# A change to a kernel

A Trainium2 kernel in raw Bass. Each change is traced through the code before it is run; then its result is given, and at the end why.

## The inputs

From the reference program:

~~~python
D_MODEL = 1024
BATCH = 1
SEQ = 512
DEPTH = 2
GRID_W = 64
CTX_LEN = 256
D_MIX = D_MODEL
BRANCH_W = D_MIX // 2
A_HEADS = 8
A_QK = BRANCH_W // (2 * A_HEADS)
A_V = 2 * A_QK
CONV_W = 3
C_HEADS = 8
C_HEAD_DIM = BRANCH_W // C_HEADS
NA_KH = 8
NA_KW = 16
D_GROUPS = 8
D_GROUP_W = BRANCH_W // D_GROUPS
Q_BLOCK = 128
ROPE_BASE = 10000.0
EPS = 1e-6
N_EVEN = (DEPTH + 1) // 2
N_ODD = DEPTH // 2
EVEN_IN = 8 * BRANCH_W
ODD_IN = 6 * BRANCH_W
N_MIXERS = 2
N_ATTN_LAYERS = (DEPTH + 1) // 2
N_SGU_LAYERS = DEPTH // 2
N_HEADS = 16
N_KV_HEADS = 4
HEAD_DIM = 64
Q_PER_KV = N_HEADS // N_KV_HEADS
WINDOW = 128
BLOCK = 128
Q_DIM = N_HEADS * HEAD_DIM
KV_DIM = N_KV_HEADS * HEAD_DIM
QKV_DIM = Q_DIM + 2 * KV_DIM
ALIBI_MAX_BIAS = 8.0
CHUNK = 128
SGU_HALF = 3 * D_MODEL
N_SGU_GROUPS = 8
SGU_GROUP_DIM = SGU_HALF // N_SGU_GROUPS
D_FF = 2816
CONV_WIDTH = 3
_drawn_inputs = setup_inputs
def setup_inputs(seed=0):
    out = dict(first_inputs(seed))
    for name, value in second_inputs(seed + 1).items():
        if name != "x":
            out[name + "_2"] = value
    return out
def setup_inputs(seed=0):
    import zlib
    import numpy as np
    out = dict(_drawn_inputs(seed))
    spreads = {}
    factors = {'lam_a': 8.0,
     'rpb_c': 6.061,
     'sgu_ln_g_2': 4.099,
     'sgu_ln_b_2': 8.0,
     'sgu_b_s_2': 2.931,
     'ffn_conv_b_2': 3.935}
    for name, (base, spread) in spreads.items():
        noise = np.random.default_rng([zlib.crc32(name.encode()), seed]).standard_normal(out[name].shape)
        drawn = base * np.exp(spread * noise) if base else spread * noise
        out[name] = __import__('jax').numpy.asarray(drawn.astype(out[name].dtype))
    for name, factor in factors.items():
        out[name] = (out[name] * factor).astype(out[name].dtype)
    return out
~~~

## The kernel

This version passes the check below. Parts that the changes do not touch are left out, as marked.

~~~python
import math
from contextlib import ExitStack
import numpy as np
import concourse.bass as bass
from concourse import mybir
from concourse.alu_op_type import AluOpType as ALU
ACT = mybir.ActivationFunctionType
AX = mybir.AxisListType.X
F32 = mybir.dt.float32
F32R = mybir.dt.float32r
ds = bass.ds
P = 128
D = 1024
KT = D // P
TX, TC = 512, 256
TA = TX + TC
WORK = 32768
RING = 3
A_HEADS, A_QK = 8, 32
# ... lines 20 to 26 left out
EPS = 1e-6
# ... lines 28 to 30 left out
def _params():
    at = 0
# ... lines 33 to 47 left out
FIRST, WIDTH_OF = {}, []
# ... lines 49 to 52 left out
def build_kernel(nc, dram, out):
    with ExitStack() as ctx:
# ... lines 55 to 61 left out
        whi = sb("whi", [P, RING, 2048])
        ring_at = (nc.sbuf_base + 31) // 32 * 32
        raw = sb("raw", [P, RING, 2048])
        wlo = nc.alloc_sbuf_tensor_at("wlo", [P, RING, 2048], F32, offset=ring_at)
        mats = sb("mats", [P, 4, P])
        ident, ones, blk, rot = (mats[:, i, :] for i in range(4))
        wave = sb("wave", [P, 2, 512])
# ... lines 69 to 73 left out
        root = sb("root", [P, 6])
# ... lines 75 to 77 left out
        eps = sb("eps", [P, 1])
        bq8 = sb("bq8", [P, 8])
        lam4 = sb("lam4", [P, 4])
# ... lines 81 to 84 left out
        hroot = nc.alloc_sbuf_tensor_at("hroot", [P, 4, 6, 2], F32, offset=temp_at + 4 * 1600)
# ... lines 86 to 91 left out
        stat = sb("stat", [P, 96])
        ps = ctx.enter_context(nc.psum_tensor("ps", [P, 8, 512], F32))
        def place(name, at, shape, dtype=F32):
            return nc.alloc_sbuf_tensor_at(name, [P, *shape], dtype, offset=work_at + 4 * at)
        def parts(name, at, shape):
            return place(name, at, shape, F32R)
        def par(name, i, n=1):
            return pc[:, ds(PARAMS[name][0] + i, n)]
        h1hi, h1lo = parts("h1hi", 0, [KT, TA]), parts("h1lo", 6144, [KT, TA])
        cx = place("ctx", 12288, [KT, TC])
        A0 = 14336
# ... lines 103 to 108 stand in the diff
        sgb = place("sgb", A0 + 17000, [TA])
        y1, y1c = place("y1", A0, [KT, TX]), place("y1c", A0 + 16384, [KT, TC])
        mod_w = [place("mod_w0", 0, [6, 2048]), place("mod_w1", A0, [6, 2048])]
# ... lines 112 to 118 stand in the diff
        oq, ok = place("oq", A0, [4, TX]), place("ok", A0 + 2048, [4, TA])
        ov = place("ov", A0 + 5120, [6, 512])
        ogn, ogd, oud, oot = (place(k, A0 + 8192 + i * 2048, [4, TX]) for i, k in enumerate(("ogn", "ogd", "oud", "oot")))
        o1hi, o1lo = parts("o1hi", 0, [KT, TX]), parts("o1lo", 4096, [KT, TX])
        dft = place("dft", 0, [2, 4, TX])
        four = place("four", 4096, [4, 1024])
        bias_t = [place(f"bias_t{i}", 10240 + i * 960, [15, 64]) for i in range(2)]
        h2hi, h2lo = parts("h2hi", 0, [KT, TX]), parts("h2lo", 4096, [KT, TX])
        y2, ywo = place("y2", 0, [KT, TX]), place("ywo", 8192, [KT, TX])
# ... lines 128 to 136 left out
        ESTK, OSTK, SSTK = ([(FIRST[k] + 1 + i) % RING for i in range(2)] for k in ("out0", "out1", "wo"))
        sq = [temp[:, i * TA:(i + 1) * TA] for i in range(2)]
        acc = temp[:, 2 * TA:3 * TA]
# ... lines 140 to 142 left out
        rx, rc, sums = ps[:, 7, :], ps[:, 6, TC:2 * TC], ps[:, 6, 48:54]
# ... lines 144 to 147 left out
        panel_done = sem("panel_done")
        params_in, consts_in, x_in, out_done = sem("params_in"), sem("consts_in"), sem("x_in"), sem("out_done")
# ... lines 150 to 155 left out
        NORM = {k: i for i, k in enumerate(NORMS)}
# ... lines 157 to 170 left out
        n_hi = {k: sem(f"{k}_hi") for k in NORMS if "pre" in k}
        n_ok = {k: sem(f"{k}_done") for k in NORMS}
        e_free, zed, cb_in, sg_in, b_free = (sem(n) for n in ("e_free", "z_made", "cb_copied",
                                                              "gate_b_made", "b_made"))
        rot_mm, rot_done = sem("rotated"), sem("rope_done")
# ... lines 176 to 183 stand in the diff
        o_free = sem("odd_free")
        fo = {k: sem(f"fourier_{k}") for k in ("const", "half", "copied", "full", "out")}
        y_free = {k: sem(f"{k}_free") for k in ("out0", "out1", "wo", "ffn0_out", "sgu_out", "ffn1_out")}
        v_free, kdup = sem("v_copied"), sem("k_doubled")
        alibi_ready, dist_in = sem("alibi_ready"), sem("dist_in")
        swa_even = sem("swa_even_heads")
        sa = {k: sem(f"swa_{k}") for k in ("scores", "negmax", "exp", "probs", "transposed",
                                           "copied", "pv", "out", "hi", "lo", "mixed")}
        ff = [{k: sem(f"ffn{i}_{k}") for k in ("scaled", "tap", "taps", "gelu", "gated")} for i in range(2)]
# ... lines 193 to 201 stand in the diff
            sp.dma_start(x[:], dram["xT"]).then_inc(x_in, 16)
            sp.dma_start(cx[:], dram["ctxT"]).then_inc(x_in, 16)
            sp.dma_start(mats[:], dram["mats"]).then_inc(params_in, 16)
            def load(phase, k, n):
                if n >= RING:
                    sp.wait_ge(panel_done, n - RING + 1)
                sp.dma_start(raw[:, n % RING, 0:WIDTH_OF[n]], dram[phase][k, :, :])\
# ... lines 209 to 218 left out
            sp.dma_start(wave[:], dram["wave"]).then_inc(consts_in, 16)
            sp.dma_start(small[:], dram["dft64"]).then_inc(consts_in, 16)
            sp.dma_start(mask64[:], dram["mask64"]).then_inc(consts_in, 16)
            for e in range(2, 16):
                load("even", e, e)
                if e in MOD1_AFTER:
                    m = MOD1_AFTER.index(e)
                    if m:
                        sp.wait_ge(mod_used, 12 + m)
                    sp.dma_start(mraw[:], dram["mod1"][m, :, :]).then_inc(mod1_in, 16)
            sp.wait_ge(mod_used, 24)
            sp.dma_start(wst[:], dram["wsT"]).then_inc(late_in, 16)
            sp.dma_start(bsb[:], dram["bs"]).then_inc(late_in, 16)
            for phase, count, width in PHASES[1:]:
                p0 = FIRST[phase]
# ... lines 234 to 240 stand in the diff
                        sp.wait_ge(sa["scores"], 16)
                    load(phase, k, n)
            for kt in range(KT):
                sp.wait_ge(n_ok["ffnpost1"], kt + 1)
                sp.dma_start(out[:, kt, :], x[:, kt, :]).then_inc(out_done, 16)
            sp.wait_ge(out_done, 16 * KT)
        @block.tensor
        def _(pe):
            def r(ap):
                return ap.bitcast(F32R)
# ... lines 251 to 262 left out
            def feature_panel(n, banks, cbank, hi, lo, kts=range(KT)):
# ... lines 264 to 269 left out
                last.then_inc(panel_done, 1)
            def paced_panel(n, banks, cbank, hi, lo, parts_made, kts=range(KT)):
# ... lines 272 to 281 left out
                last.then_inc(panel_done, 1)
            def paced_pair(n, hi, lo, parts_made):
                pe.wait_ge(split_done, n + 2)
                for kt in range(KT):
                    pe.wait_ge(parts_made, kt + 1)
                    for i in range(2):
                        for j in range(2):
                            last = x_part(n + i, 2 * i + j, j, kt, hi, lo, kt == 0, kt == KT - 1)
                        if kt == KT - 1:
                            last.then_inc(panel_done, 1)
# ... lines 292 to 327 left out
            def mod_columns(layer, k):
                pe.wait_ge(mod_rows, 12 * layer + k + 1)
                for j in range(2):
                    at = 64 * layer + 4 * k + 2 * j
# ... lines 332 to 346 left out
            def sums_added(key):
# ... lines 348 to 350 left out
                column_sums(sq[1], range(4), False, True).then_inc(n_mm, 1)
            def spread(key, tiles):
# ... lines 353 to 357 left out
            def ctx_sums(i):
# ... lines 359 to 361 left out
                column_sums(sq[1], range(4, 6), False, True).then_inc(c_mm, 1)
# ... lines 363 to 368 left out
            def transposed(o, in_):
                return pe.transpose(o, in_, ident)
# ... lines 371 to 381 left out
            def even_panel(e):
                s = e % 2
                if e in (4, 6, 8):
                    pe.wait_ge(e_free, e)
                elif e >= 10:
                    pe.wait_ge((zed, b_free)[s], (e - 8) // 2)
                elif e in (2, 3):
                    pe.wait_ge(e_free, e - 1)
                if e in (4, 5):
                    token_panel(e, 3 * s, 6, h1hi, h1lo)
                elif e == 0:
# ... lines 393 to 395 left out
            even_panel(0)
            even_panel(1)
            pe.wait_ge(mod_ready, 2)
            for k in range(8, 12):
# ... lines 400 to 411 stand in the diff
            def stacked_product(o, slot, q_at, width, k_at, n):
# ... lines 413 to 470 stand in the diff
                    last = pe.matmul(ps[:, 4, 16 * t + 2 * c:16 * t + 2 * c + 2], sq[t % 2][:, c * P:(c + 1) * P],
                                     blk[:, 0:P:64], start=True, stop=True)
                last.then_inc(ea["sums"], 1)
            for t in range(4):
                pe.wait_ge(ea["inverse"], t + 1)
                if t >= 2:
                    pe.wait_ge(ea["normed"], t - 1)
# ... lines 478 to 482 left out
                last.then_inc(ea["spread"], 1)
# ... lines 484 to 519 left out
            last.then_inc(panel_done, 1)
# ... lines 521 to 618 left out
            def swa_scores(u):
# ... lines 620 to 622 left out
                k0 = 0 if n else P
# ... lines 624 to 727 left out
        def _(act):
            order = [0, 0]
            def step(ins):
                order[1] += 1
                ins.then_inc(act_order, 1)
                act.wait_ge(act_order, order[0] + order[1])
            def tell(ins, done, value):
                ins.then_inc(done, 1)
                act.wait_ge(done, value)
            def copy(o, in_, func=ACT.Identity, **kw):
                return act.activation(o, in_, func, **kw)
# ... lines 739 to 753 left out
            def norm_root(key, tiles=range(4)):
                act.wait_ge(n_mm, 2 * NORM[key] + 1)
                tell(copy(root[:, tiles[0]:tiles[-1] + 1], sums[:, tiles[0]:tiles[-1] + 1], ACT.Sqrt, bias=eps[:, 0:1],
                          scale=1.0 / D), n_rt, 2 * NORM[key] + 1)
# ... lines 758 to 760 left out
            def hi_parts(key, hi, layer, ctx_too):
                for kt in range(KT):
                    full = sq[kt % 2]
# ... lines 764 to 767 left out
            def scaled_parts(key, after, gain):
                for kt in range(KT):
                    act.wait_ge(n_ok[after], kt + 1)
                    copy(h2hi[:, kt, :], x[:, kt, :], scale=gain(kt)).then_inc(n_hi[key], 1)
# ... lines 772 to 776 left out
            def mod_row(layer, k):
# ... lines 778 to 781 left out
                copy(rows[k % 2], mod_bank(layer, k)).then_inc(mod_rows, 1)
# ... lines 783 to 797 left out
            def features_out(n, s, o, co, func=ACT.Identity, scale=1.0):
                act.wait_ge(panel_done, n + 1)
                step(copy(co, ps[:, 4 + s, :].rearrange("p (j n) -> p j n", j=2), func, scale=scale))
                return copy(o, ps[:, 2 * s:2 * s + 2, :], func, scale=scale)
            for e in range(8):
                s = e % 2
                if e // 2 == 2:
                    act.wait_ge(panel_done, e + 1)
# ... lines 806 to 818 left out
            for j in range(4):
                e = 8 + 2 * j
                act.wait_ge(panel_done, e + 1)
                step(copy(eob[:, j, TX:TA], ps[:, 4, 0:TC]))
                tell(copy(eob[:, j, 0:TX], ps[:, 0, :]), cb_in, j + 1)
                mod_row(1, MOD1_AFTER.index(e))
                act.wait_ge(panel_done, e + 2)
                if j:
                    act.wait_ge(b_free, j)
# ... lines 828 to 899 stand in the diff
                    n, s = FIRST[phase] + k, k % 2
                    act.wait_ge(panel_done, n + 1)
                    for j in range(2):
                        kw = dict(bias=par(bias, 2 * k + j)) if bias else {}
                        square(norm, 2 * k + j, ps[:, 2 * s + j, :], **kw)
                    if bias:
                        step(copy(dst[:, 2 * k, 0:TX], ps[:, 2 * s, :], bias=par(bias, 2 * k)))
                        last = copy(dst[:, 2 * k + 1, 0:TX], ps[:, 2 * s + 1, :], bias=par(bias, 2 * k + 1))
# ... lines 908 to 911 left out
            for k in range(4):
                n, s = FIRST["out0"] + k, k % 2
                if k < 3:
                    act.wait_ge(panel_done, n + 1)
# ... lines 916 to 919 left out
                if k == 3:
                    copy(y1[:, 6:8, 0:TX], ps[:, 2:4, :]).then_inc(y_free["out0"], 1)
                    norm_root("post0")
                    act.wait_ge(panel_done, n + 1)
# ... lines 924 to 934 left out
            def odd_out(k):
                b, s = k // 2, k % 2
                act.wait_ge(panel_done, FIRST["odd"] + k + 1)
                if b == 3:
                    at = (2, 5)[s]
                    last = copy(ov[:, :, s * 256:(s + 1) * 256].rearrange("p (b t) n -> p b t n", t=2),
                                ps[:, at:at + 3, :].rearrange("p b (t n) -> p b t n", t=2))
                else:
                    at = ((0, 2), (4, 0), (2, 0), None, (0, 2), (4, 0))[b][s]
# ... lines 944 to 988 left out
            def odd_exp(u):
# ... lines 990 to 992 left out
                scr = ps[:, 2 * (u % 2):2 * (u % 2) + 2, :].rearrange("p b n -> p (b n)")
                act.activation(oprob[u % 4][:, :], scr[:, 0:TA], ACT.Exp, bias=stat[:, 8 + u % 4:9 + u % 4],
                               accum_out=stat[:, 16 + u % 4:17 + u % 4]).then_inc(oa["exp"], 1)
# ... lines 996 to 1022 left out
            for k in range(5):
                act.wait_ge(q_scaled, k + 1)
                dst = sq8[:, 2 * k:2 * k + 2, :] if k < 4 else sk2[:]
                for j in range(2):
                    ins = copy(dst[:, j, :], dst[:, j, :],
                               bias=bq8[:, 2 * k + j:2 * k + j + 1] if k < 4 else par("b_qkv", 8 + j),
                               scale=0.125 if k < 4 else 1.0)
# ... lines 1030 to 1034 left out
            def swa_exp(u):
                k0 = 0 if u % 4 else P
# ... lines 1037 to 1040 left out
                for q in range(4):
                    act.activation(
                        sprob[u % 4][:, q, k0:256],
                        ps[:, 2 * (u % 2) + q // 2, q % 2 * 256 + k0:q % 2 * 256 + 256], ACT.Exp,
                        bias=stat[:, 32 + o + q:33 + o + q], accum_out=stat[:, 48 + o + q:49 + o + q])\
                        .then_inc(sa["exp"], 1)
                copy(stat[:, 64 + o:68 + o], stat[:, 64 + o:68 + o], ACT.Exp).then_inc(sa["exp"], 1)
            def swa_copy(u):
# ... lines 1049 to 1051 left out
                k0 = 0 if u % 4 else 1
# ... lines 1053 to 1064 left out
            def swa_hi(g):
# ... lines 1066 to 1068 left out
                for half in range(2):
                    r0 = 64 * half
# ... lines 1071 to 1140 left out
        def _(dve):
            order = [0, 0]
            def step(ins):
                order[1] += 1
                ins.then_inc(dve_order, 1)
                dve.wait_ge(dve_order, order[0] + order[1])
            def tell(ins, done, value):
                ins.then_inc(done, 1)
                dve.wait_ge(done, value)
            def split_at(n):
                if n < N_PANELS:
                    slot, width = n % RING, WIDTH_OF[n]
# ... lines 1153 to 1175 left out
            def pre_norm(key, ctx_too, hi, lo, mul, shift):
                dve.wait_ge(n_mm, 2 * NORM[key] + 2)
                per = 2 if ctx_too else 1
                def low(kt):
                    full = sq[kt % 2]
# ... lines 1181 to 1187 left out
                for kt in range(KT):
                    full = sq[kt % 2]
# ... lines 1190 to 1216 left out
            def normed(key, y, kt, mul):
# ... lines 1218 to 1220 left out
            def post_norm(key, y, copied, mul):
                norm_inverse(key)
                dve.wait_ge(y_free[copied], KT if y is y2 else 4)
# ... lines 1224 to 1226 left out
            def post_then_scaled(post, y, copied, mul, pre, gain):
# ... lines 1228 to 1233 left out
                dve.wait_ge(y_free[copied], KT if y is y2 else 4)
# ... lines 1235 to 1251 left out
            def modulation(layer, a, b, count):
                cols = ps[:, 6, 64 * layer:64 * layer + 48].rearrange("p (k c) -> p k c", c=2)
# ... lines 1254 to 1265 left out
            input_scale(0)
            pre_norm("pre0", True, h1hi, h1lo, lambda kt, c: amul[:, kt, c:c + 1],
                     lambda kt, c: modc[0][:, kt, c:c + 1])
            for n in range(2, 4):
                split_at(n)
# ... lines 1271 to 1284 stand in the diff
                step(dve.tensor_scalar(ycv[:, 0:769], zpad[:, 1:770], cw[1], None, ALU.mult))
                for a in (0, 2):
                    step(dve.scalar_tensor_tensor(out=ycv[:, 0:769], in0=zpad[:, a:a + 769], scalar=cw[a],
                                                  in1=ycv[:, 0:769], op0=ALU.mult, op1=ALU.add))
                dve.wait_ge(sg_in, j + 1)
                step(dve.tensor_tensor(sgb[:, TX:TA], sgb[:, TX:TA], ps[:, 5, 0:TC], ALU.mult))
# ... lines 1291 to 1350 stand in the diff
                dve.tensor_copy(hwide[:, t, :, :].rearrange("p c (a n) -> p c a n", a=2),
                                hroot[:, t, :, :].unsqueeze(3).broadcast_to([P, 6, 2, 64])).then_inc(ea["inverse"], 1)
            for t in range(2, 4):
                split_tensor(h1hi, h1lo, np.s_[:, 4 + t, :], eob[:, t, :], ea["mixed"], t + 1)
            for t in range(4):
                dve.wait_ge(ea["spread"], t + 1)
# ... lines 1357 to 1360 left out
                split_tensor(h1hi, h1lo, np.s_[:, t, :], ega[:, t, :], ea["mixed"], t + 5)
# ... lines 1362 to 1396 left out
            dve.wait_ge(panel_done, FIRST["odd"] + 12)
            step(dve.memset(sq[0], 0.0))
            for s in range(2):
                other = 64 - 64 * s
                dve.tensor_copy(wlo[other:other + 64, OSTK[s], TA:2 * TA].bitcast(F32R), sq[0][other:other + 64, :])\
                    .then_inc(oa["zeroed"], 1)
            for f in range(4):
                dve.wait_ge(fo["full"], f + 1)
                tell(dve.tensor_tensor(ogd[:, f, :], ogd[:, f, :], ps[:, 4 + f, :], ALU.mult), fo["out"], f + 1)
            def odd_max(u):
# ... lines 1407 to 1413 left out
                scr = ps[:, b:b + 2, :].rearrange("p b n -> p (b n)")
# ... lines 1415 to 1429 left out
                split_tensor(o1hi, o1lo, np.s_[:, 4 + t, :], ogd[:, t, :], oa["mixed"], t + 1)
            for t in range(4):
                step(dve.tensor_tensor(oot[:, t, :], oot[:, t, :], ogn[:, t, :], ALU.mult))
                split_tensor(o1hi, o1lo, np.s_[:, t, :], oot[:, t, :], oa["mixed"], t + 5)
# ... lines 1434 to 1461 left out
            def swa_max(u):
                g, n = u // 4, u % 4
                k0 = 0 if n else P
                o = 4 * (u % 4)
                dve.wait_ge(sa["scores"], u + 1)
                scr = ps[:, 2 * (u % 2):2 * (u % 2) + 2, :].rearrange("p b (q n) -> p (b q) n", q=2)[:, :, k0:256]
# ... lines 1468 to 1477 left out
                    split_tensor(h2hi, h2lo, np.s_[:, t, :], so[:, t, :], sa["mixed"], t + 1)
            swa_max(0)
            swa_max(1)
            for u in range(16):
                if u + 2 < 16:
                    swa_max(u + 2)
                k0 = 0 if u % 4 else P
# ... lines 1485 to 1554 left out
            dve.wait_ge(sg["root"], 1)
# ... lines 1556 to 1563 left out
            def mix(k):
                s = k % 2
                for j in range(2):
# ... lines 1567 to 1574 left out
                    mixed = ps[:, 4 + 2 * s + j, :].rearrange("p (c n) -> p c n", c=4)
# ... lines 1576 to 1580 left out
            for k in range(12):
                split_at(p0 + k + 2)
                dve.wait_ge(panel_done, p0 + k + 1)
# ... lines 1584 to 1594 left out
        def _(pool):
            pool.wait_ge(late_in, 32)
            pool.affine_select(out=wst[:], in_=wst[:], compare_op=ALU.is_ge, fill=0.0, base=0,
                               pattern=[[0, SG_GROUPS], [1, P]], channel_multiplier=-1).then_inc(sg["ws"], 1)
            def lo_part(done, count, hi, full, out):
# ... lines 1600 to 1614 stand in the diff
                v = bias_t[h % 2][:]
                pool.tensor_tensor(v, v, mask64[:].unsqueeze(1).broadcast_to([P, 15, 64]), ALU.add)\
                    .then_inc(oa["bias"], 1)
                pool.wait_ge(oa["bias"], h + 1)
                a, s, t = h % 2 * 64, h % 2, h // 2
                pool.wait_ge(oa["hi"], 3 * (h + 1))
                lo_part(oa["lo"], 2 * h + 1, whi[a:a + 64, OSTK[s], 0:TX], oq[a:a + 64, t, :],
                        whi[64 - a:128 - a, OSTK[s], 0:TX])
                lo_part(oa["lo"], 2 * h + 2, wlo[a:a + 64, OSTK[s], 0:TA], ok[a:a + 64, t, :],
# ... lines 1624 to 1630 left out
            for g in range(KV_HEADS):
                s = g % 2
                pool.wait_ge(sa["hi"], 3 * (g + 1))
                for half in range(2):
                    r0, r1, cols = 64 * half, 64 - 64 * half, slice(half * 1024, half * 1024 + 1024)
# ... lines 1636 to 1638 left out
def _constants():
# ... lines 1640 to 1643 left out
    rot = np.zeros((P, P), f)
# ... lines 1645 to 1653 left out
    wave = np.stack([np.cos(ang.astype(np.float64)), np.sin(ang.astype(np.float64))], 1).astype(f)
# ... lines 1655 to 1662 left out
    scale = 1 / math.sqrt(TX * 64)
# ... lines 1664 to 1678 left out
def _panels(w, cols=256):
# ... lines 1680 to 1690 left out
def kernel(**inputs):
# ... lines 1692 to 1716 left out
    part = [w[:, i * 512:(i + 1) * 512] for i in range(8)]
# ... lines 1718 to 1739 left out
~~~

## The check

Each version is built for the chip and then run in the instruction-level simulator with its race detector on. The run must end, and the outputs must be finite and agree with the reference within bounds. A version can fail by a data race, a semaphore race, a deadlock, NaN or inf, wrong values, a read of memory that it has not written, or a refusal by the build. The simulator fills memory that was never written with NaN and refuses most reads of bytes that still belong to an earlier tile. The race detector takes semaphore waits and drains, with what follows from them, as order. Queue order serves between TensorE's matmuls and transposes, except in the row-tile case below; on another engine it does not order a compute instruction's write after an earlier compute instruction's read, whatever the distance. It also counts as data races, when nothing orders them, two engines on one PSUM bank and 32-partition quadrant, reads included; two matmuls from different row tiles of one tiling mode into one bank and quadrant; and two Pool instructions in which different Q7 cores both read or both write the same 16 partitions, the cores being counted from each operand's start partition. A wait on an engine's compute instruction covers its earlier compute instructions. Most reads of SBUF or PSUM bytes last written under another tensor's name are refused, padding included.

## Change 1, to the kernel above

~~~diff
--- before.py
+++ after.py
@@ -103,6 +103,7 @@
         eq, ek = place("eq", A0, [4, TA]), place("ek", A0 + 3072, [4, TA])
         ev = place("ev", A0 + 6144, [6, 512])
         hwide = place("hwide", A0, [4, 6, P])
+        eql, ekl = parts("eql", A0, [4, TA]), parts("ekl", A0 + 3072, [4, TA])
         ega, eob, eot = (place(k, A0 + 9216 + i * 3072, [4, TA]) for i, k in enumerate(("ega", "eob", "eot")))
         zpad = place("zpad", A0 + 15360, [776])
         ycv = place("ycv", A0 + 16200, [776])
@@ -112,7 +113,7 @@
         rows_t = place("rows", A0 + 17800, [512])
         rows = [rows_t[0:2, i * 256:(i + 1) * 256] for i in range(2)]
         atx = [place(f"atx{i}", i * 3072, [6, 512]) for i in range(2)]
-        atc = [place(f"atc{i}", 6144 + i * 512, [2, 256]) for i in range(2)]
+        ept = [place(f"ept{i}", i * 768, [6, P]) for i in range(4)]
         prob = [place(f"prob{i}", 7168 + i * 1536, [2, TA]) for i in range(3)]
         prob.append(temp[:, 0:2 * TA].rearrange("p (m n) -> p m n", m=2))
         oprob = [place(f"oprob{i}", 7168 + i * 768, [TA]) for i in range(4)]
@@ -176,8 +177,8 @@
         mod_in, mod1_in, mod_used, late_in = ([sem(f"mod_in{i}") for i in range(6)], sem("mod1_in"),
                                                 sem("mod_used"), sem("late_in"))
         ea = {k: sem(f"even_{k}") for k in ("scores", "negmax", "exp", "probs", "transposed",
-                                            "copied", "pv", "out", "zeroed", "hi", "lo", "sq", "sums", "root", "inverse", "spread",
-                                            "normed", "mixed", "lam", "lam_exp")}
+                                            "bank_shared", "copied", "pv", "out", "hi", "lo", "sq", "sums", "var", "root",
+                                            "inverse", "spread", "normed", "mixed", "lam", "lam_exp")}
         oa = {k: sem(f"odd_{k}") for k in ("scores", "negmax", "exp", "probs", "transposed",
                                            "copied", "pv", "out", "zeroed", "hi", "lo", "bias_in", "bias", "mixed",
                                            "biased")}
@@ -193,9 +194,14 @@
         q_scaled, u_scaled = sem("qk_scaled"), sem("sgu_u_scaled")
         sg = {k: sem(f"sgu_{k}") for k in ("v", "moments", "root", "normed", "gelu", "gated",
                                            "rowsum", "ws", "rows_copied", "uhalf")}
+        EVEN_UNITS = [(hp, t, a) for hp in range(4) for t in range(6) for a in range(2)]
+        EVEN_MOVES = [2 if t < 4 else 1 for _, t, _ in EVEN_UNITS]
+        moved = [sum(EVEN_MOVES[:u]) for u in range(len(EVEN_UNITS) + 1)]
+        ROPE = [(side, j) for j in range(4) for side in range(2)]
         block = ctx.enter_context(nc.Block())
         def mod_bank(layer, k):
-            return ps[0:2, 5 if layer == 0 and k < 8 else 7, 0:256]
+            at = 256 * layer
+            return ps[0:2, 6 if layer else 5 if k < 8 else 7, at:at + 256]
         @block.sync
         def _(sp):
             sp.dma_start(pc[:], dram["params"]).then_inc(params_in, 16)
@@ -234,7 +240,7 @@
                 for k in range(count):
                     n = p0 + k
                     if (phase, k) == ("out0", 1):
-                        sp.wait_ge(ea["scores"], 96)
+                        sp.wait_ge(ea["scores"], 48)
                     elif (phase, k) == ("out1", 1):
                         sp.wait_ge(oa["scores"], 32)
                     elif (phase, k) == ("wo", 1):
@@ -400,12 +406,18 @@
                 mod_panel(0, k)
                 mod_columns(0, k)
             for e in range(2, 16):
+                if 4 <= e < 12:
+                    side, j = ROPE[e - 4]
+                    pe.wait_ge(e_free, 2 * side + j // 2 + 1)
+                    if e > 4:
+                        pe.wait_ge(rot_done, e - 4)
+                    pe.matmul(ps[:, 7, :], rot, (eq, ek)[side][:, j, 0:TX], start=True, stop=True).then_inc(rot_mm, 1)
                 even_panel(e)
                 if e in MOD1_AFTER:
                     m = MOD1_AFTER.index(e)
-                    if m == 1:
+                    if m == 0:
                         pe.wait_ge(mod_ready, 4)
-                    if m:
+                    else:
                         mod_columns(1, m - 1)
                     mod_panel(1, m)
             mod_columns(1, 11)
@@ -413,58 +425,70 @@
                 q = r(whi[:, slot, q_at:q_at + P])
                 pe.matmul(o, q, r(wlo[:, slot, k_at:k_at + n]), start=True, stop=False)
                 return pe.matmul(o, q, r(wlo[:, slot, width + k_at:width + k_at + n]), start=False, stop=True)
+            def even_scores(u):
+                hp, t, a = EVEN_UNITS[u]
+                b, slot, at = 3 * (u % 2), ESTK[hp // 2], hp % 2 * TA
+                if t == 0 and a == 0:
+                    pe.wait_ge(ea["lo"], 2 * (hp + 1))
+                if u >= 2:
+                    pe.wait_ge(ea["exp"], 2 * (u - 1))
+                def term(o, m, i, k0, n):
+                    rows = slice(64 * a + 32 * m, 64 * a + 32 * m + 32)
+                    q = (whi[rows, slot, at + t * P:at + t * P + P], eql[rows, hp, t * P:(t + 1) * P])[i == 2]
+                    k = (wlo[rows, slot, at + k0:at + k0 + n], ekl[rows, hp, k0:k0 + n])[i == 1]
+                    return pe.matmul(o, r(q), r(k), start=i == 0, stop=i == 2)
+                if t < 4:
+                    for i in range(3):
+                        first = term(ps[:, b + 1, 0:256], 0, i, 512, 256)
+                    first.then_inc(ea["bank_shared"], 1)
+                    for i in range(3):
+                        term(ps[:, b, :], 0, i, 0, 512)
+                        term(ps[:, b + 2, :], 1, i, 256, 512)
+                    pe.wait_ge(ea["bank_shared"], 8 * hp + 2 * t + a + 1)
+                    for i in range(3):
+                        last = term(ps[:, b + 1, 256:512], 1, i, 0, 256)
+                else:
+                    for i in range(3):
+                        for m in range(2):
+                            last = term(ps[:, b + m, 0:256], m, i, 512, 256)
+                last.then_inc(ea["scores"], 1)
+            def even_pv(p, half):
+                hp, t, _ = EVEN_UNITS[2 * p]
+                kts = (range(3 * half, 3 * half + 3), range(4 + half, 5 + half))[t >= 4]
+                if half == 0:
+                    pe.wait_ge(ea["copied"], moved[2 * p + 2])
+                    if t == 4:
+                        pe.wait_ge(ea["out"], 2 * hp + 1)
+                    elif t == 0 and hp:
+                        pe.wait_ge(ea["out"], 2 * hp)
+                for kt in kts:
+                    for a in range(2):
+                        h = 2 * hp + a
+                        last = pe.matmul(ps[64 * a:64 * a + 64, 7, t % 4 * P:t % 4 * P + P], ev[:, kt, h * 64:h * 64 + 64],
+                                         ept[(2 * p + a) % 4][:, kt, :], start=kt == (0 if t < 4 else 4), stop=kt == 5)
+                if half:
+                    last.then_inc(ea["pv"], 1)
+            def even_transposes(u, kts, n):
+                if n:
+                    pe.wait_ge(ea["copied"], n)
+                for i, kt in enumerate(kts):
+                    at = kt * P if EVEN_UNITS[u][1] < 4 else (kt - 4) * P
+                    last = transposed(ps[:, 6, i * P:(i + 1) * P], prob[u % 4][:, 0, at:at + P])
+                last.then_inc(ea["transposed"], 1)
             pe.wait_ge(b_free, 4)
-            for t in range(8):
-                if t >= 2:
-                    pe.wait_ge(rot_done, t - 1)
-                src = (eq, ek)[t // 4]
-                pe.matmul(ps[:, t % 2, :], rot, src[:, t % 4, 0:TX], start=True, stop=True).then_inc(rot_mm, 1)
-            pe.wait_ge(rot_done, 8)
-            units = [(h, t) for h in range(A_HEADS) for t in range(6)]
-            def even_scores(v):
-                h, t = units[v // 2]
-                m, b = v % 2, 2 * (v % 2)
-                if v % 12 == 0:
-                    pe.wait_ge(ea["lo"], 3 * (h + 1))
-                if v >= 2:
-                    pe.wait_ge(ea["exp"], v - 1)
+            even_scores(0)
+            even_scores(1)
+            for u, (hp, t, a) in enumerate(EVEN_UNITS):
+                if u + 2 < len(EVEN_UNITS):
+                    even_scores(u + 2)
+                pe.wait_ge(ea["probs"], u + 1)
                 if t < 4:
-                    stacked_product(ps[:, b, :], ESTK[h % 2], m * TA + t * P, TA, 0, TX)
-                    last = stacked_product(ps[:, b + 1, 0:TC], ESTK[h % 2], m * TA + t * P, TA, TX, TC)
-                else:
-                    last = stacked_product(ps[:, b, 0:TC], ESTK[h % 2], m * TA + t * P, TA, TX, TC)
-                last.then_inc(ea["scores"], 1)
-            def even_pv(h, part):
-                if part == 0:
-                    pe.wait_ge(ea["copied"], 6 * h + 6)
-                    if h >= 1:
-                        pe.wait_ge(ea["out"], h)
-                if part < 3:
-                    for kt in range(2 * part, 2 * part + 2):
-                        pe.matmul(ps[0:64, 6, :], ev[:, kt, h * 64:h * 64 + 64], atx[h % 2][:, kt, :],
-                                  start=kt == 0, stop=kt == 5)
-                    return
-                for kt in range(2):
-                    last = pe.matmul(ps[0:64, 7, 0:TC], ev[:, 4 + kt, h * 64:h * 64 + 64], atc[h % 2][:, kt, :],
-                                     start=kt == 0, stop=kt == 1)
-                last.then_inc(ea["pv"], 1)
-            for v in range(6):
-                even_scores(v)
-            for u, (h, t) in enumerate(units):
-                if u + 3 < len(units):
-                    even_scores(2 * u + 6)
-                    even_scores(2 * u + 7)
-                pe.wait_ge(ea["probs"], u + 1)
-                if u >= 1:
-                    pe.wait_ge(ea["copied"], u)
-                for kt in range(6 if t < 4 else 2):
-                    last = transposed(ps[:, 4 + kt // 4, kt % 4 * P:kt % 4 * P + P],
-                                      prob[u % 4][:, 0, kt * P:(kt + 1) * P])
-                last.then_inc(ea["transposed"], 1)
-                if 1 <= t <= 4 and h:
-                    even_pv(h - 1, t - 1)
-            for part in range(4):
-                even_pv(A_HEADS - 1, part)
+                    even_transposes(u, range(4), moved[u])
+                if u >= 2:
+                    even_pv(u // 2 - 1, u % 2)
+                even_transposes(u, range(4, 6), moved[u] + (t < 4))
+            even_pv(len(EVEN_UNITS) // 2 - 1, 0)
+            even_pv(len(EVEN_UNITS) // 2 - 1, 1)
             for t in range(4):
                 pe.wait_ge(ea["sq"], t + 1)
                 for c in range(6):
@@ -828,72 +852,57 @@
                 step(copy(sgb[:, TX:TA], ps[:, 5, TC:2 * TC], ACT.Silu))
                 tell(copy(sgb[:, 0:TX], ps[:, 3, :], ACT.Silu), sg_in, j + 1)
                 mod_row(1, MOD1_AFTER.index(e + 1))
+            def even_hi(hp):
+                slot, at = ESTK[hp // 2], hp % 2 * TA
+                copy(whi[:, slot, at:at + TA].bitcast(F32R), eq[:, hp, :]).then_inc(ea["hi"], 1)
+                copy(wlo[:, slot, at:at + TA].bitcast(F32R), ek[:, hp, :]).then_inc(ea["hi"], 1)
+            act.wait_ge(panel_done, 16)
+            act.wait_ge(rot_done, 8)
+            even_hi(0)
             act.wait_ge(ea["lam"], 1)
             tell(copy(lam4[:, 0:2], lam4[:, 0:2], ACT.Exp), ea["lam_exp"], 1)
-            units = [(h, t) for h in range(A_HEADS) for t in range(6)]
-            def even_exp(v):
-                u, m = v // 2, v % 2
-                n = TA if units[u][1] < 4 else TC
-                act.wait_ge(ea["negmax"], v + 1)
+            def even_exp(u):
+                t, b = EVEN_UNITS[u][1], 3 * (u % 2)
+                act.wait_ge(ea["negmax"], u + 1)
                 if u >= 4:
-                    act.wait_ge(ea["transposed"], u - 3)
-                scr = ps[:, 2 * m:2 * m + 2, :].rearrange("p b n -> p (b n)")
-                act.activation(prob[u % 4][:, m, 0:n], scr[:, 0:n], ACT.Exp, bias=stat[:, v % 8:v % 8 + 1],
-                               accum_out=stat[:, 8 + v % 8:9 + v % 8]).then_inc(ea["exp"], 1)
+                    act.wait_ge(ea["transposed"], moved[u - 3])
+                flat = ps[:, b:b + 3, :].rearrange("p b n -> p (b n)")
+                for m in range(2):
+                    n = TA if t < 4 else TC
+                    at = m * (TA if t < 4 else 512)
+                    act.activation(prob[u % 4][:, m, 0:n], flat[:, at:at + n], ACT.Exp,
+                                   bias=stat[:, 2 * (u % 4) + m:2 * (u % 4) + m + 1],
+                                   accum_out=stat[:, 8 + u % 4:9 + u % 4] if m else stat[:, 32 + u:33 + u])\
+                        .then_inc(ea["exp"], 1)
             def even_copy(u):
-                h, t = units[u]
-                act.wait_ge(ea["transposed"], u + 1)
-                if h >= 2:
-                    act.wait_ge(ea["pv"], h - 1)
-                flat = ps[:, 4:6, :].rearrange("p b (k n) -> p (b k) n", n=P)
-                if t < 4:
-                    copy(atx[h % 2][:, :, t * P:(t + 1) * P], flat[:, 0:6, :]).then_inc(ea["copied"], 1)
-                else:
-                    copy(atc[h % 2][:, :, (t - 4) * P:(t - 3) * P], flat[:, 0:2, :]).then_inc(ea["copied"], 1)
-            def even_out(h):
-                act.wait_ge(ea["pv"], h + 1)
-                o = eot[h % 2 * 64:h % 2 * 64 + 64, h // 2, :]
-                step(copy(o[:, 0:TX], ps[0:64, 6, :]))
-                tell(copy(o[:, TX:TA], ps[0:64, 7, 0:TC]), ea["out"], h + 1)
-            def even_hi(h, part):
-                a, s, t = h % 2 * 64, h % 2, h // 2
-                if h >= 2:
-                    act.wait_ge(ea["scores"], 12 * (h - 1))
-                for m in range(2):
-                    if part == 0:
-                        r0 = a + 32 * m
-                        copy(whi[r0:r0 + 32, ESTK[s], m * TA:(m + 1) * TA].bitcast(F32R), eq[r0:r0 + 32, t, :])\
-                            .then_inc(ea["hi"], 1)
-                    else:
-                        r0 = 64 * m
-                        copy(wlo[r0:r0 + 64, ESTK[s], 0:TA].bitcast(F32R), ek[a:a + 64, t, :]).then_inc(ea["hi"], 1)
-            act.wait_ge(ea["zeroed"], 4)
-            act.wait_ge(rot_done, 8)
-            for h in range(2):
-                even_hi(h, 0)
-                even_hi(h, 1)
-            for v in range(4):
-                even_exp(v)
-            for u, (h, t) in enumerate(units):
-                if u + 2 < len(units):
-                    even_exp(2 * u + 4)
-                    even_exp(2 * u + 5)
-                if u:
-                    even_copy(u - 1)
-                if t >= 4 and h + 2 < A_HEADS:
-                    even_hi(h + 2, t - 4)
-                if t == 5 and h:
-                    even_out(h - 1)
-            even_copy(len(units) - 1)
-            even_out(A_HEADS - 1)
+                if u >= 4:
+                    act.wait_ge(ea["pv"], u // 2 - 1)
+                for i, kts in enumerate(((0, 4), (4, 6))[2 - EVEN_MOVES[u]:]):
+                    act.wait_ge(ea["transposed"], moved[u] + i + 1)
+                    copy(ept[u % 4][:, kts[0]:kts[1], :], ps[:, 6, 0:(kts[1] - kts[0]) * P]
+                         .rearrange("p (k n) -> p k n", n=P)).then_inc(ea["copied"], 1)
+            def even_out(hp, part):
+                act.wait_ge(ea["pv"], 6 * hp + (4, 6)[part])
+                cols = (slice(0, TX), slice(TX, TA))[part]
+                tell(copy(eot[:, hp, cols], ps[:, 7, 0:(TX, TC)[part]]), ea["out"], 2 * hp + part + 1)
+            even_exp(0)
+            for u, (hp, t, a) in enumerate(EVEN_UNITS):
+                if u + 1 < len(EVEN_UNITS):
+                    even_exp(u + 1)
+                even_copy(u)
+                if (t, a) == (1, 0) and hp < 3:
+                    even_hi(hp + 1)
+                if (t, a) == (0, 1) and hp:
+                    even_out(hp - 1, 1)
+                elif (t, a) == (4, 1):
+                    even_out(hp, 0)
+            even_out(3, 1)
             for t in range(4):
                 if t >= 2:
                     act.wait_ge(ea["sums"], t - 1)
                 copy(sq[t % 2], eot[:, t, :], ACT.Square).then_inc(ea["sq"], 1)
-            act.wait_ge(ea["sums"], 4)
-            tell(copy(hroot[:].rearrange("p t c a -> p t (c a)"),
-                      ps[:, 4, 0:64].rearrange("p (t n) -> p t n", n=16)[:, :, 0:12],
-                      ACT.Sqrt, bias=eps[:, 0:1], scale=1.0 / 64), ea["root"], 1)
+            act.wait_ge(ea["var"], 1)
+            tell(copy(hroot[:], hroot[:], ACT.Sqrt, scale=1.0 / 64), ea["root"], 1)
             def out_copy(phase, norm, dst, bias=None):
                 act.preload_act_table(ACT.Sqrt)
                 for k in range(4):
@@ -1271,14 +1280,28 @@
             dve.wait_ge(mod_cols, 12)
             modulation(0, 16, 24, 3)
             output_scale(0)
+            dve.wait_ge(consts_in, 48)
+            def rope(n):
+                side, j = ROPE[n]
+                src, tmp = (eq, ek)[side][:, j, 0:TX], acc[:, 0:TX]
+                dve.wait_ge(rot_mm, n + 1)
+                step(dve.tensor_tensor(tmp, ps[:, 7, :], wave[:, 1, :], ALU.mult))
+                step(dve.tensor_tensor(src, src, wave[:, 0, :], ALU.mult))
+                tell(dve.tensor_tensor(src, src, tmp, ALU.add), rot_done, n + 1)
             for n in range(4, 9):
+                if n >= 6:
+                    rope(n - 6)
                 split_at(n)
             step(dve.memset(zpad[:, 0:771], 0.0))
             for j in range(4):
+                if j < 3:
+                    rope(3 + 2 * j)
                 split_at(9 + 2 * j)
                 dve.wait_ge(cb_in, j + 1)
                 step(dve.tensor_tensor(zpad[:, 514:770], eob[:, j, TX:TA], ps[:, 4, TC:2 * TC], ALU.mult))
                 tell(dve.tensor_tensor(zpad[:, 1:513], eob[:, j, 0:TX], ps[:, 1, :], ALU.mult), zed, j + 1)
+                if j < 2:
+                    rope(4 + 2 * j)
                 if j < 3:
                     split_at(10 + 2 * j)
                 cw = [par("conv_b", 4 * tap_i + j) for tap_i in range(3)]
@@ -1291,60 +1314,59 @@
                 step(dve.tensor_tensor(sgb[:, 0:TX], sgb[:, 0:TX], ps[:, 2, :], ALU.mult))
                 step(dve.tensor_tensor(eob[:, j, TX:TA], sgb[:, TX:TA], ycv[:, 513:769], ALU.mult))
                 tell(dve.tensor_tensor(eob[:, j, 0:TX], sgb[:, 0:TX], ycv[:, 0:512], ALU.mult), b_free, j + 1)
+            def even_lo(hp):
+                slot, at = ESTK[hp // 2], hp % 2 * TA
+                for i, (lo, full, hi) in enumerate(((eql, eq, whi), (ekl, ek, wlo))):
+                    dve.wait_ge(ea["hi"], 2 * hp + i + 1)
+                    dve.tensor_tensor(lo[:, hp, :], full[:, hp, :], hi[:, slot, at:at + TA], ALU.subtract)\
+                        .then_inc(ea["lo"], 1)
+            even_lo(0)
             dve.wait_ge(mod_cols, 24)
             modulation(1, 0, 24, 5)
-            dve.wait_ge(panel_done, 16)
-            step(dve.memset(sq[0], 0.0))
-            for s in range(2):
-                dve.tensor_copy(whi[:, ESTK[s], 0:2 * TA].bitcast(F32R).rearrange("p (m n) -> p m n", m=2),
-                                sq[0].unsqueeze(1).broadcast_to([P, 2, TA])).then_inc(ea["zeroed"], 1)
-                other = 64 - 64 * s
-                dve.tensor_copy(wlo[other:other + 64, ESTK[s], TA:2 * TA].bitcast(F32R), sq[0][other:other + 64, :])\
-                    .then_inc(ea["zeroed"], 1)
-            dve.wait_ge(consts_in, 48)
-            for t in range(8):
-                src = (eq, ek)[t // 4][:, t % 4, 0:TX]
-                dve.wait_ge(rot_mm, t + 1)
-                tmp = sgb[:, 0:TX]
-                step(dve.tensor_tensor(tmp, ps[:, t % 2, :], wave[:, 1, :], ALU.mult))
-                step(dve.tensor_tensor(src, src, wave[:, 0, :], ALU.mult))
-                tell(dve.tensor_tensor(src, src, tmp, ALU.add), rot_done, t + 1)
             lamp = par("lam", 0, 128).rearrange("p (a b n) -> p a b n", a=2, b=2)
             step(dve.tensor_tensor(lam_t[:].rearrange("p (a n) -> p a n", a=2), lamp[:, :, 0, :], lamp[:, :, 1, :], ALU.mult))
             tell(dve.tensor_reduce(lam4[:, 0:2], lam_t[:].rearrange("p (a n) -> p a n", a=2), AX, ALU.add), ea["lam"], 1)
             dve.wait_ge(ea["lam_exp"], 1)
             step(dve.tensor_tensor(lam4[:, 2:3], lam4[:, 1:2], lam4[:, 0:1], ALU.subtract))
             step(dve.tensor_scalar(lam4[:, 3:4], lam4[:, 2:3], -LAM0, None, ALU.add))
-            units = [(h, t) for h in range(A_HEADS) for t in range(6)]
-            def even_max(v):
-                n = TA if units[v // 2][1] < 4 else TC
-                dve.wait_ge(ea["scores"], v + 1)
-                scr = ps[:, 2 * (v % 2):2 * (v % 2) + 2, :].rearrange("p b n -> p (b n)")
-                dve.tensor_reduce(stat[:, v % 8:v % 8 + 1], scr[:, 0:n], AX, ALU.max, negate=True)\
-                    .then_inc(ea["negmax"], 1)
-            for v in range(4):
-                even_max(v)
-            for u, (h, t) in enumerate(units):
-                if u + 2 < len(units):
-                    even_max(2 * u + 4)
-                    even_max(2 * u + 5)
+            def even_max(u):
+                b, o = 3 * (u % 2), 2 * (u % 4)
+                dve.wait_ge(ea["scores"], u + 1)
+                if EVEN_UNITS[u][1] < 4:
+                    scr = ps[:, b:b + 3, :].rearrange("p b n -> p (b n)").rearrange("p (m n) -> p m n", m=2)
+                else:
+                    scr = ps[:, b:b + 2, 0:TC]
+                dve.tensor_reduce(stat[:, o:o + 2], scr, AX, ALU.max, negate=True).then_inc(ea["negmax"], 1)
+            even_max(0)
+            even_max(1)
+            for u, (hp, t, a) in enumerate(EVEN_UNITS):
                 n = TA if t < 4 else TC
-                o = 2 * (u % 4)
+                i = u % 4
                 dve.wait_ge(ea["exp"], 2 * u + 2)
-                step(dve.reciprocal(stat[:, 16 + o:18 + o], stat[:, 8 + o:10 + o]))
-                step(dve.tensor_tensor(stat[:, 17 + o:18 + o], stat[:, 17 + o:18 + o], lam4[:, 3:4], ALU.mult))
-                p = prob[u % 4]
-                step(dve.tensor_scalar(p[:, 0, 0:n], p[:, 0, 0:n], stat[:, 16 + o:17 + o], None, ALU.mult))
-                tell(dve.scalar_tensor_tensor(out=p[:, 0, 0:n], in0=p[:, 1, 0:n], scalar=stat[:, 17 + o:18 + o],
-                                              in1=p[:, 0, 0:n], op0=ALU.mult, op1=ALU.add), ea["probs"], u + 1)
-                if (h, t) == (7, 1):
+                step(dve.reciprocal(stat[:, 12 + i:13 + i], stat[:, 8 + i:9 + i]))
+                step(dve.scalar_tensor_tensor(out=stat[:, 16 + i:17 + i], in0=stat[:, 32 + u:33 + u], scalar=lam4[:, 3:4],
+                                              in1=stat[:, 12 + i:13 + i], op0=ALU.mult, op1=ALU.mult))
+                p = prob[i]
+                dve.scalar_tensor_tensor(out=p[:, 0, 0:n], in0=p[:, 1, 0:n], scalar=stat[:, 16 + i:17 + i],
+                                         in1=p[:, 0, 0:n], op0=ALU.mult, op1=ALU.add).then_inc(ea["probs"], 1)
+                if u + 2 < len(EVEN_UNITS):
+                    even_max(u + 2)
+                if (t, a) == (2, 0) and hp < 3:
+                    even_lo(hp + 1)
+                if u == 40:
                     split_at(FIRST["out0"])
+            step(dve.scalar_tensor_tensor(out=stat[:, 32:80], in0=stat[:, 32:80], scalar=64 * EPS, in1=stat[:, 32:80],
+                                          op0=ALU.mult, op1=ALU.mult))
             dve.wait_ge(ea["out"], 8)
             for t in range(4):
                 step(dve.scalar_tensor_tensor(out=ega[:, t, :], in0=eot[:, t, :], scalar=subl[:, 0:1], in1=ega[:, t, :],
                                               op0=ALU.mult, op1=ALU.mult))
             for t in range(2):
                 split_tensor(h1hi, h1lo, np.s_[:, 4 + t, :], eob[:, t, :], ea["mixed"], t + 1)
+            dve.wait_ge(ea["sums"], 4)
+            tell(dve.tensor_tensor(hroot[:].rearrange("p t c a -> p t (c a)"),
+                                   ps[:, 4, 0:64].rearrange("p (t n) -> p t n", n=16)[:, :, 0:12],
+                                   stat[:, 32:80].rearrange("p (t n) -> p t n", n=12), ALU.add), ea["var"], 1)
             dve.wait_ge(ea["root"], 1)
             step(dve.reciprocal(hroot[:], hroot[:]))
             for t in range(4):
@@ -1600,15 +1622,6 @@
                 pool.tensor_tensor(out.bitcast(F32R), full, hi, ALU.subtract).then_inc(done, 1)
                 pool.wait_ge(done, count)
             pool.wait_ge(sg["ws"], 1)
-            for h in range(A_HEADS):
-                a, s, t = h % 2 * 64, h % 2, h // 2
-                pool.wait_ge(ea["hi"], 4 * (h + 1))
-                for m in range(2):
-                    r0, r1 = a + 32 * m, 64 - a + 32 * m
-                    lo_part(ea["lo"], 3 * h + m + 1, whi[r0:r0 + 32, ESTK[s], m * TA:(m + 1) * TA], eq[r0:r0 + 32, t, :],
-                            whi[r1:r1 + 32, ESTK[s], m * TA:(m + 1) * TA])
-                lo_part(ea["lo"], 3 * h + 3, wlo[a:a + 64, ESTK[s], 0:TA], ek[a:a + 64, t, :],
-                        wlo[a:a + 64, ESTK[s], TA:2 * TA])
             pool.wait_ge(consts_in, 48)
             for h in range(8):
                 pool.wait_ge(oa["bias_in"], 16 * (h + 1))
~~~

### Trace

1. Hunks in order.
- `eql`/`ekl`: F32R names at A0 and A0+3072, the bytes of `eq`/`ek`.
- `atc` becomes four `ept` of 768 words at words 0..3071.
- Semaphores: `zeroed` leaves `ea`; `bank_shared` and `var` join.
- `EVEN_UNITS` (48), `moved` and `ROPE`; `mod_bank` for layer 1 moves to bank 6, columns 256:512.
- SP gate for out0 panel 1: scores 96 becomes 48.
- PE: rotation matmuls go into e=4..11 through bank 7; `mod_ready` 4 moves to m=0; scores, transposes and PV are rewritten.
- ACT: hi copies, exp, copies, outs and root are rewritten.
- DVE: ropes interleave, `even_lo`, max and probs change.
- Pool: the even low-part loop goes.

2. Rotation order. At e=4 PE waits `e_free` 1 and writes bank 7; e=5 waits `rot_done` 1. DVE does splits 4 and 5, then `rope(0)`, split 6, `rope(1)`, split 7, `rope(2)`, split 8, `rope(3)`, split 9. Panel 4 needs split 4 and panel 5 needs split 5, both before the rope that depends on them. At e=8 PE needs `rot_done` 4, which `rope(3)` gives. At e=9 it needs 5, from `rope(4)` after `zed` 1; that needs `cb_in` 1, hence panel 8, already issued. At e=10, value 6 comes from `rope(5)` after `b_free` 1, which needs panel 9 through `sg_in`. At e=11, value 7 is `rope(6)`, after `zed` 2 from panel 10. `rope(7)` opens j=2. Eight ropes, no cycle.

3. Rope data. `e_free` needed is 1,3,1,3,2,4,2,4 for (side, j), matching q panels 0,1 and k panels 2,3. Bank 7 held layer 0 rows and `rx`; panel 0 onward needs the normalised input, and `mod_columns(0,k)` waits for each row copy. Temporary `acc` is words 1536..2303 of `temp`. Which of the unprinted aliases share those words is in left-out lines; `hroot` at 1600 is written much later.

4. Does moving layer 1 rows to bank 6 meet another engine? `mod_panel(1,0)` follows `mod_ready` 4, the same guard that protected the first layer 1 column write there. For m>=1, `mod_columns(1,m-1)` waits `mod_rows`, so the ACT read has ended before either PE write. DVE reads bank 6 next only after `mod_cols` 24. Columns 64..111 and 256..511 are disjoint, and each group finishes before the next clears written-bits.

5. Aliasing. `even_hi` reads `eq[:,hp]` after `rot_done` 8 and `panel_done` 16, into slots 2 and 0 at 0 or 768 (end 1536 <= 2048). `even_lo` waits `hi` 2hp+1 and 2hp+2, reads `eq` and writes `eql` on the same bytes, elementwise with equal start. PE reads only `eql`, `ekl`, `whi` and `wlo`, last written under those names. No slot region is reused. SP's gate of 48 equals the 48 score increments.

6. Score banks. Unit u uses b=0 or 3. For t<4: m=0 goes to bank b and b+1[0:256]; m=1 to b+1[256:512] and b+2. Row tiles 64a and 64a+32 meet only in b+1. Does a wait part them? The first group increments `bank_shared` and the second waits 8hp+2t+a+1: u=0 gives 1, u=1 gives 2, hp=1 first gives 9, last (3,3,1) gives 32. That matches eight such units per hp. For t>=4 banks b and b+1 are apart. Unit u+2 waits exp 2(u+1), so the earlier unit is finished. Flat positions: m=1 begins at 768, key 0, correct. Terms: hi·hi, hi·klo, qlo·hi.

7. Does the 32-row operand obey the partition rule? Starts are 0, 32, 64 and 96, which the Trainium skill's TensorE page gives as the row tile positions. Outputs have 128 columns from partition 0. It stands.

8. Exp, max and probs. `even_max(u)` writes stat 2(u%4)..+1; unit u+2 replaces the slot of u-2, whose exp DVE has awaited. Exp accumulates S1 in 32+u (32..79 < 96) and S2 in 8+u%4. Exp u>=4 waits `moved[u-3]`, so unit u-4 was transposed, hence its probs done. DVE reads stat 16+i in the probs instruction and rewrites it four units later: that unit's exp wait leads through transposed to probs u+1, which orders the write after the read. ACT and DVE read one bank only in max-then-exp order.

9. Transposes. `moved` is 0,2,4,...,16,17,18,19,20. At u=0 PE writes bank 6 after probs 1, so after DVE's `modulation(1)`. The second portion waits copied moved[u]+1, and ACT copies the first after transposed moved[u]+1. For t>=4 there is one portion. At u=47, the total is 80 and all counts agree. `ept[u%4]` waits pv u//2-1: u=4 needs 1, pair 0, which PE ends at u=3.

10. PV. Bank 7 rows 64a, columns t%4*128; a=0 and a=1 use different quadrants, so each start clears only its own bits. `even_out(0,0)` at u=9 waits pv 4, pair 3, ended in PE trip 9 before that trip's transposes; PE starts pair 4 in trip 10 with out 1. `even_out(0,1)` at u=13 waits pv 6; PE ends pair 5 in trip 13, between portions, and pair 6 waits out 2. ACT's copy of 13 needs the second portion, which needs only the first copy. No circle. The last is pv 24, out 8.

11. Can the pipeline stall at a pair change? Scores 12 are issued in PE trip 10 and need lo 4; ACT gives hi at u=2, DVE lo at u=4. Before scores 0, PE waits `b_free` 4 and lo 2; ACT's `even_hi(0)` comes before its `lam` wait, and DVE's `even_lo(0)` before `mod_cols` 24, already on PE's earlier path. Clear.

12. Values. Unnormalised output is S1 times the former one: p0 - lam·(S1/S2)·p1. The norm needs eps·S1²; `stat` becomes 64·EPS·S1², added to sums, then scaled by 1/64 under Sqrt. Index 12hp+2t+a equals sums index t-major, c, a. Scale cancels.

13. Tail. DVE writes h1 parts over `ept` and `prob` after out 8, which rests on pv 24 and so on every transpose. DVE writes `hroot` after sums 4, ACT after `var` 1, DVE after `root`. `hwide` replaces `eql` after all scores. Removing Pool's loop removes its `hi` waits; its next writes wait `bias_in`, whose DMA gate is unprinted.

14. Forecast: no fault follows from the printed lines. The riskiest new access is the second row tile's write into bank b+1, closed by `pe.wait_ge(ea["bank_shared"], 8 * hp + 2 * t + a + 1)`. Residual doubt lies in unprinted aliases of `acc`. A pass is expected.

Verdict before the run: it passes the check (chance of passing: 77 in 100).

### Result

The version passed the check. It also gave the right result on a Trainium2 chip.

## Why change 1 passed

A near version failed with a data race:

~~~text
PsumBankConflict: PSUM bank conflict (core 0): PE WRITE(ps) and the earlier PE WRITE(ps) both use PSUM bank 1, partitions 0-31, and nothing orders them: the earlier instruction is PE instruction #1937 and engine PE is only synchronized with PE instructions through #1932. PSUM collision: two Tensor Engine matmuls from different row tiles (stationary operands at SBUF partitions 0 and 32, tiling mode 32x128) write the same PSUM bank quadrant (partitions 0-127 and 0-127) without ordering. The PE array runs different row tiles of one tiling mode concurrently; on trn2 this is NRT error 1004 (PSUM_COLLISION) at 4 or more fp32 columns per matmul and silently wrong sums at 1-2 columns.
[cut]
~~~

From that version to this one:

~~~diff
--- before.py
+++ after.py
@@ -178,5 +178,5 @@
                                                 sem("mod_used"), sem("late_in"))
         ea = {k: sem(f"even_{k}") for k in ("scores", "negmax", "exp", "probs", "transposed",
-                                            "copied", "pv", "out", "hi", "lo", "sq", "sums", "var", "root",
+                                            "bank_shared", "copied", "pv", "out", "hi", "lo", "sq", "sums", "var", "root",
                                             "inverse", "spread", "normed", "mixed", "lam", "lam_exp")}
         oa = {k: sem(f"odd_{k}") for k in ("scores", "negmax", "exp", "probs", "transposed",
@@ -440,8 +440,10 @@
                 if t < 4:
                     for i in range(3):
-                        term(ps[:, b + 1, 0:256], 0, i, 512, 256)
+                        first = term(ps[:, b + 1, 0:256], 0, i, 512, 256)
+                    first.then_inc(ea["bank_shared"], 1)
                     for i in range(3):
                         term(ps[:, b, :], 0, i, 0, 512)
                         term(ps[:, b + 2, :], 1, i, 256, 512)
+                    pe.wait_ge(ea["bank_shared"], 8 * hp + 2 * t + a + 1)
                     for i in range(3):
                         last = term(ps[:, b + 1, 256:512], 1, i, 0, 256)
~~~

The place that could most easily have broken is the shared middle bank `b + 1`. For t < 4, the m=0 map writes `ps[:, b + 1, 0:256]` from SBUF rows 64a. The m=1 map writes `ps[:, b + 1, 256:512]` from rows 64a + 32. These are two row tiles in one bank and in the same quadrants; disjoint columns do not help. The Trainium skill's PSUM page states this rule for different row tiles, and the message repeats it.

The near version had neither `first.then_inc(ea["bank_shared"], 1)` nor the matching wait. Its run reports two PE writes to bank 1 from stationary operands at partitions 0 and 32, with nothing ordering them. Bank 1 is `b + 1` for b = 0, and partitions 0 and 32 are a = 0 with m = 0 and 1. The pair is therefore likely the first and last groups of such a unit; the message does not quote the lines.

In this version the third matmul of the first group increments the semaphore. `pe.wait_ge(ea["bank_shared"], 8 * hp + 2 * t + a + 1)` stands before the last group, after the six matmuls into banks b and b + 2. The values run 1 to 32, one for each unit with t < 4. Reuse of the bank by unit u + 2 is held by `pe.wait_ge(ea["exp"], 2 * (u - 1))`.

The trace in hindsight. The forecast was right. Step 6 decided it: it asked whether a wait parts the two row tiles in bank b+1 and recounted the values to 32. The other recounts hold as well: eight ropes, 80 moves, pv 24, out 8, and the index 12hp+2t+a. Step 3 left the aliases of `acc` to unprinted lines, and took from unprinted code that panel 0 follows the normalised input; step 13 left the DMA gate behind `bias_in` open. The simulator's pass closes these doubts for the checker, and the correct chip output is separate evidence for the chip.

To carry over. When 32-row matmuls from different row tiles of one tiling mode are packed into one PSUM bank and quadrant, even at disjoint columns, look for a wait or an explicit drain between the tiles' groups and, for a semaphore wait, recount its value over the units that increment it, since queue order does not serve there.
